# A change to a kernel

A Trainium2 kernel in Tile. Each change is traced through the code before it is run; then its result is given, and at the end why.

## The inputs

From the reference program:

~~~python
D_MODEL = 4096
BATCH = 1
SEQ = 256
DEPTH = 1
D_MIX = D_MODEL
HEAD_DIM = 128
W_A = 3 * D_MIX // 8
W_B = 5 * D_MIX // 16
W_C = D_MIX - W_A - W_B
H_A = W_A // HEAD_DIM
H_B = W_B // HEAD_DIM
CONV_WIDTH = 31
CHUNK = 128
POOL_WINDOWS = (2, 4, 8, 16)
N_POOL_GROUPS = len(POOL_WINDOWS)
C_GROUP = W_C // N_POOL_GROUPS
EPS = 1e-6
COL_WIDTHS = (W_A, W_A, W_A, W_B, W_B, W_B, W_C, W_C)
P_IN = 3 * W_A + 3 * W_B + 2 * W_C
SPLITS = (W_A, 2 * W_A, 3 * W_A, 3 * W_A + W_B, 3 * W_A + 2 * W_B, 3 * W_A + 3 * W_B, 3 * W_A + 3 * W_B + W_C)
kernel_name = "hybrid_conv_gmlp_pool_parallel_heads"
_first_inputs = setup_inputs
_narrow_inputs = setup_inputs
_drawn_inputs = setup_inputs
def setup_inputs(seed: int = 0) -> dict:
    key = jax.random.key(seed)
    ks = jax.random.split(key, 20)
    f32 = jnp.float32
    nrm = lambda k, shape, scale: jax.random.normal(k, shape, f32) * scale
    return {
        "x": nrm(ks[0], (BATCH, SEQ, D_MODEL), 1.0),
        "norm_g": 1.0 + nrm(ks[1], (DEPTH, D_MODEL), 0.02),
        "w_in": nrm(ks[2], (DEPTH, D_MODEL, P_IN), D_MODEL ** -0.5),
        "conv_w": nrm(ks[3], (DEPTH, CONV_WIDTH, W_A), CONV_WIDTH ** -0.5),
        "conv_b": nrm(ks[4], (DEPTH, W_A), 0.02),
        "a_ln_g": 1.0 + nrm(ks[5], (DEPTH, W_A), 0.02),
        "a_ln_b": nrm(ks[6], (DEPTH, W_A), 0.02),
        "a_pw": nrm(ks[7], (DEPTH, W_A, W_A), W_A ** -0.5),
        "b_ln_g": 1.0 + nrm(ks[8], (DEPTH, W_B), 0.02),
        "b_ln_b": nrm(ks[9], (DEPTH, W_B), 0.02),
        "b_ws": nrm(ks[10], (DEPTH, H_B, CHUNK, CHUNK), CHUNK ** -0.5),
        "b_bias": 1.0 + nrm(ks[11], (DEPTH, H_B, CHUNK), 0.02),
        "c_w": nrm(ks[12], (DEPTH, N_POOL_GROUPS, C_GROUP, C_GROUP), C_GROUP ** -0.5),
        "c_scale": 1.0 + nrm(ks[13], (DEPTH, W_C), 0.1),
        "w_out": nrm(ks[14], (DEPTH, D_MIX, D_MODEL), D_MIX ** -0.5),
        "final_g": 1.0 + nrm(ks[15], (D_MODEL,), 0.02),
    }
def setup_inputs(seed=0):
    import zlib
    import numpy as np
    out = dict(_first_inputs(seed))
    spreads = {}
    factors = {'norm_g': 4.441,
     'conv_b': 33.108,
     'a_ln_g': 64.0,
     'a_ln_b': 64.0,
     'b_ln_g': 44.379,
     'b_ln_b': 40.729,
     'b_bias': 31.315,
     'final_g': 7.997,
     'c_scale': 4.339}
    for name, (base, spread) in spreads.items():
        noise = np.random.default_rng([zlib.crc32(name.encode()), seed]).standard_normal(out[name].shape)
        drawn = base * np.exp(spread * noise) if base else spread * noise
        out[name] = __import__('jax').numpy.asarray(drawn.astype(out[name].dtype))
    for name, factor in factors.items():
        out[name] = (out[name] * factor).astype(out[name].dtype)
    return out
def setup_inputs(seed=0):
    out = dict(_narrow_inputs(seed))
    wider = {'a_ln_g': 8.74,
     'a_ln_b': 9.02,
     'b_ln_g': 5.36,
     'b_ln_b': 5.35,
     'b_bias': 5.15,
     'c_scale': 5.21,
     'final_g': 3.18}
    for name, times in wider.items():
        mean = out[name].mean()
        out[name] = (mean + times * (out[name] - mean)).astype(out[name].dtype)
    return out
def setup_inputs(seed=0):
    import zlib
    import numpy as np
    out = dict(_drawn_inputs(seed))
    spreads = {}
    factors = {}
    for name, (base, spread) in spreads.items():
        noise = np.random.default_rng([zlib.crc32(name.encode()), seed]).standard_normal(out[name].shape)
        drawn = base * np.exp(spread * noise) if base else spread * noise
        out[name] = __import__('jax').numpy.asarray(drawn.astype(out[name].dtype))
    for name, factor in factors.items():
        out[name] = (out[name] * factor).astype(out[name].dtype)
    return out
~~~

## The kernel

This version passes the check below. Parts that the changes do not touch are left out, as marked.

~~~python
from collections import deque
from contextlib import ExitStack
import numpy as np
import concourse.bass as bass
import concourse.tile as tile
from concourse import mybir
from concourse._compat import with_exitstack
F32 = mybir.dt.float32
F32R = mybir.dt.float32r
AF = mybir.ActivationFunctionType
ALU = mybir.AluOpType
PSUM = bass.MemoryType.PSUM
P = 128
D = 4096
S = 256
W_A, W_B, W_C = 1536, 1280, 1280
TA, TB, TC = W_A // P, W_B // P, W_C // P
KT = D // P
TAPS = 31
PAD = TAPS - 1
CPAD = 16
POOL_WINDOWS = (2, 4, 8, 16)
EPS = 1e-6
GELU_C = 0.044715
# ... lines 25 to 42 stand in the diff
C_BLOCKS = {0: [0, 1, 2], 1: [0, 1, 2], 2: [0, 1, 2, 3, 4], 3: [2, 3, 4], 4: [2, 3, 4]}
C_PIECES = [[0, 1], [2], [3, 4]]
PN = 0
PCW = PN + KT
PCB = PCW + TA * TAPS
PLG = PCB + TA
PLB = PLG + TA
PCS = PLB + TA
NPAR = PCS + TC
@with_exitstack
def trunk(ctx: ExitStack, tc: tile.TileContext, x, xt, params, w1, wv, w2, w_pw, w_c, w_o, wst, bbias, blg, blb, fg, out):
    nc = tc.nc
    const = ctx.enter_context(tc.tile_pool(name="const", bufs=1))
    acts = ctx.enter_context(tc.tile_pool(name="acts", bufs=1))
    wpool = ctx.enter_context(tc.tile_pool(name="wpool", bufs=1))
    tmp = ctx.enter_context(tc.tile_pool(name="tmp", bufs=1))
    ps_acc = ctx.enter_context(tc.tile_pool(name="ps_acc", bufs=6, space=PSUM))
# ... lines 60 to 74 stand in the diff
        hi, lo, use = pending.popleft()
        use(hi, lo)
    def feed(hi, lo, use):
        pending.append((hi, lo, use))
        if len(pending) > AHEAD:
            use_next()
    def drain():
        while pending:
            use_next()
    class Source:
        def __init__(self, ap):
            self.ap, self.at = ap, 0
        def load(self, n):
            t = wpool.tile([P, 2048], F32, tag="raw", name="w_raw", bufs=4)
            src = self.ap[self.at : self.at + P * n].rearrange("(p n) -> p n", p=P)
            nc.sync.dma_start(out=t[:, :n], in_=src)
            self.at += P * n
            return t
    def split(raw):
        n = raw.shape[-1]
        hi = wpool.tile([P, SUB], F32R, tag="hi", name="w_hi", bufs=3)
        lo = wpool.tile([P, SUB], F32R, tag="lo", name="w_lo", bufs=3)
# ... lines 97 to 103 stand in the diff
            raw = source.load(per * width)
            for j in range(0, per, nk):
                hi, lo = split(raw[:, j * width : (j + nk) * width])
                feed(
                    hi.rearrange("p (k w) -> p k w", k=nk),
# ... lines 109 to 126 stand in the diff
    r_tok = const.tile([P, 2], F32, name="r_tok")
    r_bc = const.tile([P, S], F32, name="r_bc")
    def small(name, shape, bufs=2):
        return tmp.tile(shape, F32, tag=name, name=name, bufs=bufs)
    def rsqrt(out_ap, a, n, tag):
        s = small(f"{tag}_s", [P, n], 1)
        nc.scalar.activation(out=s, in_=a, func=AF.Sqrt)
        y = small(f"{tag}_y", [P, n], 1)
        nc.vector.reciprocal(out=y, in_=s)
        nc.vector.tensor_tensor(out=s, in0=y, in1=y, op=ALU.mult)
        nc.vector.tensor_tensor(out=s, in0=s, in1=a, op=ALU.mult)
        nc.vector.tensor_scalar(out=s, in0=s, scalar1=-0.5, scalar2=1.5, op0=ALU.mult, op1=ALU.add)
        nc.vector.tensor_tensor(out=out_ap, in0=y, in1=s, op=ALU.mult)
# ... lines 140 to 145 stand in the diff
        nc.sync.dma_start(out=raw[:, : n * S], in_=src)
        for j in range(n):
            k = k0 + j
            t = act_tile()
            g = par[:, PN + k : PN + k + 1]
            piece = raw[:, j * S : (j + 1) * S]
            nc.scalar.activation(out=t[:, :S], in_=piece, func=AF.Copy, scale=g)
            nc.vector.scalar_tensor_tensor(
# ... lines 154 to 185 stand in the diff
            f, l = first and i == 0, last and i == len(rhs) - 1
            if not f:
                nc.tensor.matmul(ps[:, S:], lhsT=lo[:, i, w], rhs=a[:, :S], start=False, stop=False)
            nc.tensor.matmul(ps, lhsT=hi[:, i, w], rhs=a, start=f, stop=l and not f)
            if f:
                nc.tensor.matmul(ps[:, S:], lhsT=lo[:, i, w], rhs=a[:, :S], start=False, stop=l)
    def sum_halves(ps):
# ... lines 193 to 198 stand in the diff
        acc = {}
        def use(k0, nk, hi, lo):
            for i, item in enumerate(group):
                if k0 == 0:
                    acc[i] = ps_acc.tile([P, 512], F32, name="ps_acc")
                stationary_tile(acc[i], i, range(k0, k0 + nk), hi, lo, rhs[k0 : k0 + nk], k0 == 0, k0 + nk == n_k)
                if k0 + nk == n_k:
                    evacuate(item, acc.pop(i))
            if done:
                done(k0 + nk)
        stream(source, n_k, P * len(group), use)
    mid_ctx = ExitStack()
    mid = mid_ctx.enter_context(tc.tile_pool(name="mid", bufs=1))
    h_a = mid.tile([P, TA, PAD + S], F32, tag="m1", name="h_a")
    c_a = mid.tile([P, TA, S], F32, name="c_a")
# ... lines 214 to 220 stand in the diff
    def sigmoid_of(z, **kw):
        s = small("s", [P, S], 3)
        nc.scalar.activation(out=s, in_=z, func=AF.Sigmoid, **kw)
# ... lines 224 to 269 stand in the diff
        "a_glu": post_glu,
        "b_u": post_u,
        "b_gate": post_b_gate,
        "c_in": post_c_in,
        "c_gate": post_c_gate,
        "a_gate": post_a_gate,
# ... lines 276 to 284 stand in the diff
                    src = h_a[:, m, j : j + S]
                    if j == 0:
                        nc.vector.tensor_scalar(
                            out=c_a[:, m], in0=src, scalar1=w, scalar2=par[:, PCB + m : PCB + m + 1], op0=ALU.mult, op1=ALU.add
                        )
                    else:
# ... lines 291 to 297 stand in the diff
        return ps[:, :S]
# ... lines 299 to 376 stand in the diff
            for c in range(2):
                nc.tensor.matmul(
                    ps[:, c * P : (c + 1) * P],
                    lhsT=v[:, c, h * P : (h + 1) * P],
                    rhs=ws_sb[:, 0, h * P : (h + 1) * P],
# ... lines 382 to 396 stand in the diff
            halves = [(0, P, (m * P) // 320)]
            if (m * P) // 320 != (m * P + P - 1) // 320:
                halves = [(0, 64, (m * P) // 320), (64, P, (m * P + 64) // 320)]
            src = c[:, m]
            sums = [src]
            for lvl in range(max(g for _, _, g in halves) + 1):
                step = 1 << lvl
# ... lines 404 to 410 stand in the diff
                        w = POOL_WINDOWS[g]
                        fix = small("fix", [P, CPAD], 2)
                        nc.vector.tensor_tensor(
                            out=fix[p0:p1, : w - 1], in0=s[p0:p1, CPAD : CPAD + w - 1], in1=recip[p0:p1, : w - 1], op=ALU.mult
                        )
                        nc.vector.tensor_tensor(
                            out=c[p0:p1, m, CPAD : CPAD + w - 1],
                            in0=fix[p0:p1, : w - 1],
                            in1=c[p0:p1, m, CPAD : CPAD + w - 1],
                            op=ALU.subtract,
                        )
                        nc.vector.scalar_tensor_tensor(
                            out=c[p0:p1, m, CPAD + w - 1 :],
                            in0=s[p0:p1, CPAD + w - 1 :],
                            scalar=1.0 / w,
                            in1=c[p0:p1, m, CPAD + w - 1 :],
# ... lines 427 to 433 stand in the diff
    def first_group():
        group = first[0]
        acc = [ps_acc.tile([P, 512], F32, name="ps_acc") for _ in group]
        def use(k0, nk, hi, lo):
            for i, item in enumerate(group):
                stationary_tile(acc[i], i, None, hi, lo, xhl[k0 : k0 + nk], k0 == 0, k0 + nk == KT)
                if k0 + nk == KT:
                    evacuate_in(item, acc[i])
        at = 2
        for k0 in range(0, KT, 4):
            raw = src_w1.load(2048)
            if at < KT:
                n = min(4 if at < 8 else 8, KT - at)
                load_xt(at, n)
                at += n
            for j in (0, 2):
                hi, lo = split(raw[:, j * 512 : (j + 2) * 512])
                feed(
                    hi.rearrange("p (k w) -> p k w", k=2),
# ... lines 453 to 462 stand in the diff
    nc.sync.dma_start(out=ws_sb[:, 0], in_=wst)
    nc.sync.dma_start(out=ws_sb[:, 1], in_=bbias.partition_broadcast(P))
    ws3 = ws_sb[:, 0].rearrange("q (h p) -> q h p", p=P)
    nc.gpsimd.affine_select(
        out=ws3, in_=ws3, compare_op=ALU.is_ge, fill=0.0, base=0, pattern=[[0, TB], [1, P]], channel_multiplier=-1
    )
    def rows_product(ps, c, hi, lo, act, i, w0, w, f, l):
        th, tl = slice(c * P, (c + 1) * P), slice(S + c * P, S + (c + 1) * P)
        ws = slice(w0, w0 + w)
# ... lines 472 to 478 stand in the diff
            for c in range(2):
                if k0 == 0:
                    acc.append(ps_acc.tile([P, 512], F32, name="ps_acc"))
                for i in range(nk):
                    k = k0 + i
# ... lines 484 to 524 stand in the diff
        for piece in C_PIECES:
            blocks = [(k, m) for m in piece for k in C_BLOCKS[m]]
            raw = src_c.load(len(blocks) * P)
            hi, lo = split(raw[:, : len(blocks) * P])
            def use(hi, lo, piece=piece, half=half):
                at = 0
                for m in piece:
                    ks = C_BLOCKS[m]
                    ps = ps_acc.tile([P, 512], F32, name="ps_acc")
                    hb = hi[:, at * P : (at + len(ks)) * P].rearrange("p (k w) -> p k w", w=P)
                    lb = lo[:, at * P : (at + len(ks)) * P].rearrange("p (k w) -> p k w", w=P)
                    stationary_tile(ps, 0, None, hb, lb, [d_hl[5 * half + k] for k in ks], True, True)
# ... lines 537 to 542 stand in the diff
                        scalar=par[:, PCS + mm : PCS + mm + 1],
                        in1=late["c_gate"][:, mm],
                        op0=ALU.mult,
# ... lines 546 to 560 stand in the diff
    xn = outp.tile([P, 2, D], F32, name="xn")
    fg_bc = outp.tile([P, D], F32, name="fg_bc")
    ssq = outp.tile([P, 2, 8], F32, name="ssq")
    nc.sync.dma_start(out=fg_bc, in_=fg.partition_broadcast(P))
    y_hl = yb + yc + ya
    src_o = Source(w_o)
    def evacuate_out(c, ps, c0, w):
        z = xn[:, c, c0 : c0 + w]
        nc.vector.tensor_tensor(out=z, in0=ps[:, :w], in1=z, op=ALU.add)
        nc.scalar.activation(out=ps[:, :w], in_=z, func=AF.Square, accum_out=ssq[:, c, c0 // 512 : c0 // 512 + 1])
        nc.vector.tensor_tensor(out=z, in0=z, in1=fg_bc[:, c0 : c0 + w], op=ALU.mult)
    for c0 in range(0, D, 512):
        nc.sync.dma_start(out=xn[:, :, c0 : c0 + 512], in_=x[:, c0 : c0 + 512].rearrange("(c p) d -> p c d", p=P))
        project_rows(src_o, y_hl, c0, 512, evacuate_out)
    drain()
    for c in range(2):
        a = small("fin_a", [P, 1], 2)
        nc.vector.tensor_reduce(out=a, in_=ssq[:, c], axis=mybir.AxisListType.X, op=ALU.add)
        nc.vector.tensor_scalar(out=a, in0=a, scalar1=1.0 / D, scalar2=EPS, op0=ALU.mult, op1=ALU.add)
        r = small("fin_r", [P, 1], 2)
        rsqrt(r, a, 1, f"rf{c}")
        for q in range(4):
            z = xn[:, c, q * 1024 : (q + 1) * 1024]
            if q % 2:
                nc.scalar.activation(out=z, in_=z, func=AF.Copy, scale=r)
            else:
                nc.vector.tensor_scalar(out=z, in0=z, scalar1=r, scalar2=None, op0=ALU.mult)
            nc.sync.dma_start(out=out[c * P : (c + 1) * P, q * 1024 : (q + 1) * 1024], in_=z)
def _blocks(w, width, per):
    k = w.shape[0] // P
    return w.reshape(k // per, per, P, width).transpose(0, 2, 1, 3).reshape(-1)
def _stationary(w, groups):
    return [_blocks(np.concatenate([w[:, c : c + P] for _, _, c in g], axis=1), P * len(g), 2048 // (P * len(g))) for g in groups]
def _layout(inputs):
    a = {k: np.asarray(v) for k, v in inputs.items()}
    x = np.ascontiguousarray(a["x"][0])
    xt = x.T.reshape(KT, P, S)
    pieces, at = [], 0
    for n in [2, 4, 4] + [8] * 4:
        n = min(n, KT - at)
        if n > 0:
            pieces.append(xt[at : at + n].transpose(1, 0, 2).reshape(-1))
            at += n
    def cols(v):
        return v.reshape(-1, P).T
    params = np.concatenate(
        [
            cols(a["norm_g"][0]),
            a["conv_w"][0].reshape(TAPS, TA, P).transpose(2, 1, 0).reshape(P, TA * TAPS),
            cols(a["conv_b"][0]),
            cols(a["a_ln_g"][0]),
            cols(a["a_ln_b"][0]),
            cols(a["c_scale"][0]),
        ],
        axis=1,
    )
    w_in, w_out, pw, cw = a["w_in"][0], a["w_out"][0], a["a_pw"][0], a["c_w"][0]
    cblocks = []
    for half in range(2):
        full = np.zeros((640, 640), cw.dtype)
        for g in range(2):
            full[g * 320 : (g + 1) * 320, g * 320 : (g + 1) * 320] = cw[2 * half + g]
        for piece in C_PIECES:
            b = [full[k * P : (k + 1) * P, m * P : (m + 1) * P] for m in piece for k in C_BLOCKS[m]]
            cblocks.append(np.concatenate(b, axis=1).reshape(-1))
    order = np.concatenate([np.arange(W_A, D), np.arange(W_A)])
    w_o = w_out[order]
    return {
        "x": x,
        "xt": np.concatenate(pieces),
        "params": np.ascontiguousarray(params),
        "w1": np.concatenate(_stationary(w_in, groups_of(FIRST))),
        "wv": np.concatenate([_blocks(w_in[:, V_COL + c0 : V_COL + c0 + w], w, 2048 // w) for c0, w in V_CHUNKS]),
        "w2": np.concatenate(_stationary(w_in, groups_of(REST))),
        "w_pw": np.concatenate([_blocks(pw[:, g : g + 512], 512, 4) for g in range(0, W_A, 512)]),
        "w_c": np.concatenate(cblocks),
        "w_o": np.concatenate([_blocks(w_o[:, c : c + 512], 512, 4) for c in range(0, D, 512)]),
        "wst": np.ascontiguousarray(a["b_ws"][0].transpose(2, 0, 1).reshape(P, TB * P)),
        "bbias": np.ascontiguousarray(a["b_bias"][0].reshape(-1)),
        "blg": np.ascontiguousarray(a["b_ln_g"][0]),
# ... lines 641 to 643 left out
def kernel(**inputs):
    import concourse.bacc as _bacc
    from concourse.bass_utils import run_bass_kernel_spmd as _run
    nc = _bacc.Bacc("TRN2", target_bir_lowering=False, num_devices=1)
    arrays, args = {}, []
    for name, a in _layout(inputs).items():
        arrays[f"in_{name}_dram"] = a
        args.append(nc.dram_tensor(f"in_{name}_dram", a.shape, mybir.dt.from_np(a.dtype), kind="ExternalInput").ap())
    args.append(nc.dram_tensor("out_0_dram", (S, D), F32, kind="ExternalOutput").ap())
# ... lines 653 to 655 left out
    return r.results[0]["out_0_dram"].reshape(1, S, D)
~~~

## The check

Each version is built for the chip and then run in the instruction-level simulator with its race detector on. The run must end, and the outputs must be finite and agree with the reference within bounds. A version can fail by a data race, a semaphore race, a deadlock, NaN or inf, wrong values, a read of memory that it has not written, or a refusal by the build. The simulator fills memory that was never written with NaN and refuses most reads of bytes that still belong to an earlier tile. Tile gives a tile its slot at its first write; tiles of one tag take their slots in the order in which the code first writes them, while other ready work may be reordered; a deadlock over slots is found when the kernel is built.

## Change 1, to the kernel above

~~~diff
--- before.py
+++ after.py
@@ -25,18 +25,18 @@
 GELU_S = 1.5957691216057308
 SUB = 1024
 OFF = np.cumsum([0, W_A, W_A, W_A, W_B, W_B, W_B, W_C, W_C])
-FIRST = [("a_val", int(OFF[0]), TA), ("a_glu", int(OFF[1]), TA)]
+FIRST = [(n, int(OFF[i]) + m * P, 4, m) for m in range(0, TA, 4) for n, i in (("a_val", 0), ("a_glu", 1))]
 V_COL = int(OFF[4])
 V_CHUNKS = [(0, 512), (512, 512), (1024, 256)]
 REST = [
-    ("b_u", int(OFF[3]), TB),
-    ("b_gate", int(OFF[5]), TB),
-    ("c_in", int(OFF[6]), TC),
-    ("c_gate", int(OFF[7]), TC),
-    ("a_gate", int(OFF[2]), TA),
+    ("b_u", int(OFF[3]), TB, 0),
+    ("b_gate", int(OFF[5]), TB, 0),
+    ("c_in", int(OFF[6]), TC, 0),
+    ("c_gate", int(OFF[7]), TC, 0),
+    ("a_gate", int(OFF[2]), TA, 0),
 ]
 def tiles_of(sections):
-    return [(name, m, col + m * P) for name, col, n in sections for m in range(n)]
+    return [(name, first + i, col + i * P) for name, col, n, first in sections for i in range(n)]
 def groups_of(sections):
     t = tiles_of(sections)
     return [t[i : i + 4] for i in range(0, len(t), 4)]
@@ -60,15 +60,43 @@
     ps_aux = ctx.enter_context(tc.tile_pool(name="ps_aux", bufs=2, space=PSUM))
     def f32(ap):
         return ap.bitcast(F32)
-    beside = deque()
-    def run_beside(n):
-        while n > 0 and beside:
-            try:
-                n -= next(beside[0]) or 1
-            except StopIteration:
-                beside.popleft()
-    def finish_beside():
-        run_beside(1 << 30)
+    CREDIT = 1300
+    urgent, slow = deque(), deque()
+    credit, clock, asleep = [0], [0], {}
+    def step(q, task):
+        try:
+            n = next(task)
+            if n < 0:
+                asleep[task] = clock[0] - n
+            else:
+                credit[0] -= n
+        except StopIteration:
+            q.remove(task)
+    def run_one():
+        for q in (urgent, slow):
+            for task in q:
+                if asleep.get(task, 0) <= clock[0]:
+                    step(q, task)
+                    return True
+                if q is urgent:
+                    break
+        return False
+    def run_beside():
+        clock[0] += 1
+        credit[0] = min(credit[0] + CREDIT, 2 * CREDIT)
+        while credit[0] > 0 and run_one():
+            pass
+    def finish(task):
+        while task in slow:
+            step(slow, task)
+    def finish_all():
+        while urgent or slow:
+            clock[0] += 1
+            run_one()
+    def ew(n, mode=1):
+        return int(65 + n / 0.96 / mode)
+    E = ew(S)
+    WAIT = -3
     AHEAD = 2
     pending = deque()
     def use_next():
@@ -97,7 +125,7 @@
         nc.scalar.copy(out=hi[:, :n], in_=raw)
         nc.vector.tensor_tensor(out=lo[:, :n], in0=raw, in1=f32(hi[:, :n]), op=ALU.subtract)
         return hi, lo
-    def stream(source, n_k, width, use, beside_n=3):
+    def stream(source, n_k, width, use):
         nk = SUB // width
         per = 2 * nk
         for k0 in range(0, n_k, per):
@@ -109,18 +137,12 @@
                     lo.rearrange("p (k w) -> p k w", k=nk),
                     lambda h, l, k=k0 + j: use(k, nk, h, l),
                 )
-                run_beside(beside_n)
+                run_beside()
     par = const.tile([P, NPAR], F32, name="par")
     nc.sync.dma_start(out=par[:, :KT], in_=params[:, :KT])
-    xsrc = []
     src_w1 = Source(w1)
     ones = const.tile([P, P], F32, name="ones")
     nc.gpsimd.memset(ones, 1.0)
-    ident = const.tile([P, P], F32, name="ident")
-    nc.gpsimd.memset(ident, 0.0)
-    nc.gpsimd.affine_select(
-        out=ident, in_=ident, compare_op=ALU.not_equal, fill=1.0, base=0, pattern=[[-1, P]], channel_multiplier=1
-    )
     recip = const.tile([P, CPAD], F32, name="recip")
     for t in range(CPAD):
         nc.gpsimd.memset(recip[:, t : t + 1], 1.0 / (t + 1))
@@ -140,6 +162,15 @@
     def act_tile():
         return acts.tile([P, 2 * S], F32R, tag="act", name="act", bufs=KT)
     xhl = []
+    xsq = small("gb", [P, 2 * S], 2)
+    def add_squares(raw, n):
+        for j in range(0, n, 2):
+            piece = raw[:, j * S : (j + 2) * S]
+            if len(xhl) == n and j == 0:
+                nc.vector.tensor_copy(out=xsq, in_=piece)
+            else:
+                nc.vector.tensor_tensor(out=xsq, in0=xsq, in1=piece, op=ALU.add)
+            yield ew(2 * S)
     def load_xt(k0, n):
         raw = wpool.tile([P, 2048], F32, tag="raw", name="x_raw", bufs=4)
         src = xt[k0 * P * S : (k0 + n) * P * S].rearrange("(p n) -> p n", p=P)
@@ -154,32 +185,29 @@
                 out=t[:, S:], in0=piece, scalar=g, in1=f32(t[:, :S]), op0=ALU.mult, op1=ALU.subtract
             )
             xhl.append(t)
+        nc.scalar.activation(out=raw[:, : n * S], in_=raw[:, : n * S], func=AF.Square)
+        urgent.append(add_squares(raw, n))
     def to_act(src):
         t = act_tile()
         nc.scalar.copy(out=t[:, :S], in_=src)
         nc.vector.tensor_tensor(out=t[:, S:], in0=src, in1=f32(t[:, :S]), op=ALU.subtract)
         return t
     def token_factors():
-        ssq = small("ssq_x", [P, 2, 2], 1)
+        nc.vector.tensor_tensor(out=xsq[:, :S], in0=xsq[:, :S], in1=xsq[:, S:], op=ALU.add)
+        ps = ps_aux.tile([P, 512], F32, name="ps_aux")
+        nc.tensor.matmul(ps[:, :S], lhsT=ones, rhs=xsq[:, :S], start=True, stop=True)
+        pt = ps_aux.tile([P, 512], F32, name="ps_aux")
         for c in range(2):
-            for h in range(2):
-                raw = wpool.tile([P, 2048], F32, tag="raw", name="x_rows", bufs=4)
-                nc.sync.dma_start(out=raw, in_=x[c * P : (c + 1) * P, h * 2048 : (h + 1) * 2048])
-                nc.scalar.activation(out=raw, in_=raw, func=AF.Square, accum_out=ssq[:, c, h : h + 1])
-                yield
-        a = small("a_x", [P, 2], 1)
-        nc.vector.tensor_tensor(out=a, in0=ssq[:, :, 0], in1=ssq[:, :, 1], op=ALU.add)
-        nc.vector.tensor_scalar(out=a, in0=a, scalar1=1.0 / D, scalar2=EPS, op0=ALU.mult, op1=ALU.add)
-        rsqrt(r_tok, a, 2, "rx")
-        yield 3
-        diag = small("q", [P, 2, P], 2)
-        for c in range(2):
-            nc.vector.tensor_scalar(out=diag[:, c], in0=ident, scalar1=r_tok[:, c : c + 1], scalar2=None, op0=ALU.mult)
-        yield 9
-        ps = ps_aux.tile([P, 512], F32, name="ps_aux")
-        nc.tensor.matmul(ps[:, :S], lhsT=ones, rhs=diag.rearrange("p c t -> p (c t)"), start=True, stop=True)
-        yield 9
-        nc.scalar.copy(out=r_bc, in_=ps[:, :S])
+            nc.tensor.matmul(pt[:, c : c + 1], lhsT=xsq[:, c * P : (c + 1) * P], rhs=ones[:, :1], start=True, stop=True)
+        yield WAIT
+        a = small("ln_mu", [P, S], 1)
+        nc.scalar.activation(out=a, in_=ps[:, :S], func=AF.Copy, scale=1.0 / D, bias=EPS)
+        at = small("a_x", [P, 2], 1)
+        nc.scalar.activation(out=at, in_=pt[:, :2], func=AF.Copy, scale=1.0 / D, bias=EPS)
+        yield -1
+        rsqrt(r_bc, a, S, "ra")
+        rsqrt(r_tok, at, 2, "rv")
+        yield 6 * E
     def stationary_tile(ps, m, ks, hi, lo, rhs, first, last):
         for i, a in enumerate(rhs):
             w = slice(m * P, (m + 1) * P)
@@ -193,6 +221,7 @@
         t = small("t", [P, S], 4)
         nc.scalar.copy(out=t, in_=ps[:, S:])
         nc.vector.tensor_tensor(out=t, in0=ps[:, :S], in1=t, op=ALU.add)
+        credit[0] -= E
         return t
     def project(source, rhs, group, evacuate, done=None):
         n_k = len(rhs)
@@ -214,7 +243,7 @@
     u_b = mid.tile([P, TB, S], F32, name="u_b")
     v = mid.tile([P, 2, W_B], F32, tag="m2", name="v")
     ws_sb = mid.tile([P, 2, W_B], F32, tag="m3", name="ws_sb")
-    late = {}
+    late, tasks = {}, {}
     nc.gpsimd.memset(h_a[:, :, :PAD], 0.0)
     def times_r(t, o):
         nc.vector.tensor_tensor(out=o, in0=t, in1=r_bc, op=ALU.mult)
@@ -224,46 +253,55 @@
         return s
     def post_val(m, t):
         times_r(t, h_a[:, m, PAD:])
-        yield
+        yield E
     def post_glu(m, t):
         times_r(t, t)
         s = sigmoid_of(t)
-        yield
+        yield E
         nc.vector.tensor_tensor(out=h_a[:, m, PAD:], in0=h_a[:, m, PAD:], in1=s, op=ALU.mult)
-        yield
+        yield E
     def gelu_into(o, z, n):
         q = small("q", [P, n], 2)
         s = small("sg", [P, n], 2)
         nc.scalar.activation(out=q, in_=z, func=AF.Square)
-        yield
+        yield 0
         nc.vector.tensor_scalar(out=q, in0=q, scalar1=GELU_C, scalar2=1.0, op0=ALU.mult, op1=ALU.add)
         nc.vector.tensor_tensor(out=q, in0=q, in1=z, op=ALU.mult)
-        yield
+        yield ew(n, 2) + ew(n)
         nc.scalar.activation(out=s, in_=q, func=AF.Sigmoid, scale=GELU_S)
-        yield
+        yield 0
         nc.vector.tensor_tensor(out=o, in0=z, in1=s, op=ALU.mult)
-        yield
+        yield ew(n)
     def post_u(m, t):
         times_r(t, t)
-        yield
+        yield E
         yield from gelu_into(u_b[:, m], t, S)
     def silu_into(o, t):
         times_r(t, t)
-        yield
         s = sigmoid_of(t)
-        yield
+        yield E
         nc.vector.tensor_tensor(out=o, in0=t, in1=s, op=ALU.mult)
-        yield
+        yield E
     def post_b_gate(m, t):
         yield from silu_into(t, t)
         nc.vector.tensor_tensor(out=u_b[:, m], in0=u_b[:, m], in1=t, op=ALU.mult)
-        yield
+        yield E
     def post_c_in(m, t):
+        if "c" not in late:
+            finish(tasks["mix"])
+            late["c"] = mid.tile([P, TC, CPAD + S], F32, tag="m2", name="c_in")
+            late["c_gate"] = mid.tile([P, TC, S], F32, tag="m3", name="c_gate")
+            nc.gpsimd.memset(late["c"][:, :, :CPAD], 0.0)
         times_r(t, late["c"][:, m, CPAD:])
-        yield
+        yield E
+        if m == TC - 1:
+            tasks["pool"] = pool_c()
+            slow.append(tasks["pool"])
     def post_c_gate(m, t):
         yield from silu_into(late["c_gate"][:, m], t)
     def post_a_gate(m, t):
+        if "a_gate" not in late:
+            late["a_gate"] = mid.tile([P, TA, S], F32, tag="m1", name="a_gate")
         yield from silu_into(late["a_gate"][:, m], t)
     POST = {
         "a_val": post_val,
@@ -276,9 +314,11 @@
     }
     def evacuate_in(item, ps):
         name, m, _ = item
-        beside.append(POST[name](m, sum_halves(ps)))
-    def conv_a():
-        for m0 in range(0, TA, 2):
+        urgent.append(POST[name](m, sum_halves(ps)))
+        if name == "a_glu" and m % 4 == 3:
+            slow.append(conv_a(m - 3))
+    def conv_a(first):
+        for m0 in (first, first + 2):
             for j in range(TAPS):
                 for m in (m0, m0 + 1):
                     w = par[:, PCW + m * TAPS + j : PCW + m * TAPS + j + 1]
@@ -291,7 +331,10 @@
                         nc.vector.scalar_tensor_tensor(
                             out=c_a[:, m], in0=src, scalar=w, in1=c_a[:, m], op0=ALU.mult, op1=ALU.add
                         )
-                    yield
+                yield 2 * E
+        if first + 4 == TA:
+            tasks["norm_a"] = norm_a()
+            slow.append(tasks["norm_a"])
     def over_channels(acc):
         ps = ps_aux.tile([P, 512], F32, name="ps_aux")
         nc.tensor.matmul(ps[:, :S], lhsT=ones, rhs=acc, start=True, stop=True)
@@ -299,78 +342,79 @@
     def norm_a():
         acc = small("ln_acc", [P, S], 1)
         nc.vector.tensor_tensor(out=acc, in0=c_a[:, 0], in1=c_a[:, 1], op=ALU.add)
-        yield
+        yield E
         for m in range(2, TA):
             nc.vector.tensor_tensor(out=acc, in0=acc, in1=c_a[:, m], op=ALU.add)
-            yield
-        yield 9
+            yield E
+        yield WAIT
         ps = over_channels(acc)
-        yield 9
+        yield WAIT
         mu = small("ln_mu", [P, S], 1)
         nc.scalar.activation(out=mu, in_=ps, func=AF.Copy, scale=1.0 / W_A)
-        yield
+        yield E
         acc2 = small("ln_acc", [P, S], 1)
         for m in range(TA):
             nc.vector.tensor_tensor(out=c_a[:, m], in0=c_a[:, m], in1=mu, op=ALU.subtract)
-            yield
+            yield E
             s = acc2 if m == 0 else small("s", [P, S], 3)
             nc.scalar.activation(out=s, in_=c_a[:, m], func=AF.Square)
+            yield E
             if m:
-                yield
                 nc.vector.tensor_tensor(out=acc2, in0=acc2, in1=s, op=ALU.add)
-            yield
-        yield 9
+        yield WAIT
         ps = over_channels(acc2)
-        yield 9
+        yield WAIT
         a = small("ln_mu", [P, S], 1)
         nc.scalar.activation(out=a, in_=ps, func=AF.Copy, scale=1.0 / W_A, bias=EPS)
+        yield E
         rs = small("ln_rs", [P, S], 1)
         rsqrt(rs, a, S, "ra")
-        yield 4
+        yield 6 * E
         for m in range(TA):
             g, b = par[:, PLG + m : PLG + m + 1], par[:, PLB + m : PLB + m + 1]
             z = c_a[:, m]
             nc.vector.tensor_tensor(out=z, in0=z, in1=rs, op=ALU.mult)
-            yield
             nc.vector.tensor_scalar(out=z, in0=z, scalar1=g, scalar2=b, op0=ALU.mult, op1=ALU.add)
             s = sigmoid_of(z)
-            yield
+            yield E + ew(S, 2)
             nc.vector.tensor_tensor(out=z, in0=z, in1=s, op=ALU.mult)
-            yield
+            yield E
     def evacuate_v(c, ps, c0, w):
         z = v[:, c, c0 : c0 + w]
         nc.scalar.activation(out=z, in_=ps[:, :w], func=AF.Copy, scale=r_tok[:, c : c + 1])
-        beside.append(gelu_into(z, z, w))
+        urgent.append(gelu_into(z, z, w))
+        if c == 1 and c0 + w == W_B:
+            urgent.append(start_norm_v())
+    def start_norm_v():
+        yield 0
+        slow.appendleft(norm_v())
     def norm_v():
         stats = small("bn", [P, 2, len(V_CHUNKS), nc.vector.BN_STATS_DIM], 1)
         mv = small("bn_mv", [P, 2, 2], 1)
         for c in range(2):
             for i, (c0, w) in enumerate(V_CHUNKS):
                 nc.vector.bn_stats(out=stats[:, c, i], in_=v[:, c, c0 : c0 + w])
-                yield 2
+                yield ew(w)
             nc.vector.bn_aggr(out=mv[:, c], in_=stats[:, c])
-            yield
+            yield E // 4
         a = small("bn_a", [P, 2], 1)
         nc.vector.tensor_scalar(out=a, in0=mv[:, :, 1], scalar1=EPS, scalar2=None, op0=ALU.add)
         rs = small("bn_rs", [P, 2], 1)
         rsqrt(rs, a, 2, "rv")
-        yield 4
-        gb = {}
+        yield WAIT
         for c0, w in V_CHUNKS:
+            gb = {}
             for name, src in (("g", blg), ("b", blb)):
                 t = small("gb", [P, 512], 2)
                 nc.sync.dma_start(out=t[:, :w], in_=src[c0 : c0 + w].partition_broadcast(P))
                 gb[name] = t[:, :w]
+            yield 0
             for c in range(2):
                 z = v[:, c, c0 : c0 + w]
-                nc.vector.tensor_scalar(
-                    out=z, in0=z, scalar1=mv[:, c, 0:1], scalar2=rs[:, c : c + 1], op0=ALU.subtract, op1=ALU.mult
-                )
-                yield
-                nc.vector.tensor_tensor(out=z, in0=z, in1=gb["g"], op=ALU.mult)
-                yield 2
-                nc.vector.tensor_tensor(out=z, in0=z, in1=gb["b"], op=ALU.add)
-                yield 2
+                nc.vector.scalar_tensor_tensor(out=z, in0=z, scalar=mv[:, c, 0:1], in1=gb["g"], op0=ALU.subtract, op1=ALU.mult)
+                yield ew(w)
+                nc.vector.scalar_tensor_tensor(out=z, in0=z, scalar=rs[:, c : c + 1], in1=gb["b"], op0=ALU.mult, op1=ALU.add)
+                yield ew(w)
     def mix_b():
         for h in range(TB):
             ps = ps_aux.tile([P, 512], F32, name="ps_aux")
@@ -382,15 +426,14 @@
                     start=True,
                     stop=True,
                 )
-            t = small("t", [P, S], 4)
-            yield 3
+            t = small("m", [P, S], 1)
+            yield -2
             for c in range(2):
                 nc.vector.tensor_tensor(
                     out=t[:, c * P : (c + 1) * P], in0=ps[:, c * P : (c + 1) * P], in1=ws_sb[:, 1, h * P : (h + 1) * P], op=ALU.add
                 )
-            yield 2
             nc.vector.tensor_tensor(out=u_b[:, h], in0=u_b[:, h], in1=t, op=ALU.mult)
-            yield
+            yield 2 * E + 65
     def pool_c():
         c = late["c"]
         for m in range(TC):
@@ -404,7 +447,7 @@
                 s = small(f"win{lvl % 2}", [P, CPAD + S], 1)
                 nc.vector.tensor_tensor(out=s[:, step:], in0=sums[-1][:, step:], in1=sums[-1][:, : CPAD + S - step], op=ALU.add)
                 nc.gpsimd.memset(s[:, :step], 0.0)
-                yield
+                yield E
                 sums.append(s)
                 for p0, p1, g in halves:
                     if g == lvl:
@@ -427,7 +470,7 @@
                             op0=ALU.mult,
                             op1=ALU.subtract,
                         )
-                        yield 2
+                        yield E + 150
     src_wv, src_w2 = Source(wv), Source(w2)
     load_xt(0, 2)
     first = groups_of(FIRST)
@@ -453,10 +496,10 @@
                     lo.rearrange("p (k w) -> p k w", k=2),
                     lambda h, l, k=k0 + j: use(k, 2, h, l),
                 )
-                run_beside(3)
+                run_beside()
             if k0 == 16:
                 nc.sync.dma_start(out=par[:, KT:], in_=params[:, KT:])
-                beside.append(token_factors())
+        urgent.append(token_factors())
     first_group()
     for group in first[1:]:
         project(src_w1, xhl, group, evacuate_in)
@@ -472,7 +515,7 @@
         nc.tensor.matmul(ps[:, :w], lhsT=act[:, th], rhs=hi[:, i, ws], start=f, stop=False)
         nc.tensor.matmul(ps[:, :w], lhsT=act[:, th], rhs=lo[:, i, ws], start=False, stop=False)
         nc.tensor.matmul(ps[:, :w], lhsT=act[:, tl], rhs=hi[:, i, ws], start=False, stop=l)
-    def project_rows(source, rhs, c0, w, evacuate, beside_n=3):
+    def project_rows(source, rhs, c0, w, evacuate):
         acc = []
         n_k = len(rhs)
         def use(k0, nk, hi, lo):
@@ -484,41 +527,32 @@
                     rows_product(acc[c], c, hi, lo, rhs[k], i, 0, w, k == 0, k == n_k - 1)
                 if k0 + nk == n_k:
                     evacuate(c, acc[c], c0, w)
-        stream(source, n_k, w, use, beside_n)
+        stream(source, n_k, w, use)
     for c0, w in V_CHUNKS:
         project_rows(src_wv, xhl, c0, w, evacuate_v)
-    def later(*gens):
-        for g in gens:
-            yield from g()
+    hl = {}
+    def convert(k_done):
+        while len(hl) < k_done:
+            i = len(hl)
+            if i < TC:
+                if i == 0:
+                    finish(tasks["pool"])
+                hl[i] = to_act(late["c"][:, i, CPAD:])
+            elif i < TC + TA:
+                if i == TC:
+                    finish(tasks["norm_a"])
+                hl[i] = to_act(c_a[:, i - TC])
+            else:
+                hl[i] = to_act(u_b[:, i - TC - TA])
+            credit[0] -= E
     rest = groups_of(REST)
-    ready = {}
-    queue_b = deque()
     for gi, group in enumerate(rest):
-        names = {n for n, _, _ in group}
-        if gi == 1:
-            beside.append(later(norm_v, conv_a, norm_a))
-        if "c_in" in names and "c" not in late:
-            pass
-        ready[gi] = names
-        if gi == 5:
-            drain()
-            finish_beside()
-            beside.append(mix_b())
-            drain()
-            finish_beside()
-            late["c"] = mid.tile([P, TC, CPAD + S], F32, tag="m2", name="c_in")
-            late["c_gate"] = mid.tile([P, TC, S], F32, tag="m3", name="c_gate")
-            nc.gpsimd.memset(late["c"][:, :, :CPAD], 0.0)
-            late["a_gate"] = mid.tile([P, TA, S], F32, tag="m1", name="a_gate")
-        if gi == 9:
-            beside.append(pool_c())
-        last = gi == len(rest) - 1
-        project(src_w2, xhl, group, evacuate_in)
+        if gi == 3:
+            tasks["mix"] = mix_b()
+            slow.append(tasks["mix"])
+        project(src_w2, xhl, group, evacuate_in, convert if gi == len(rest) - 1 else None)
     drain()
-    finish_beside()
-    d_hl = [to_act(late["c"][:, m, CPAD:]) for m in range(TC)]
-    h_hl = [to_act(c_a[:, m]) for m in range(TA)]
-    yb = [to_act(u_b[:, m]) for m in range(TB)]
+    d_hl, h_hl, yb = [[hl[i] for i in r] for r in (range(TC), range(TC, TC + TA), range(TC + TA, KT))]
     yc, ya = [], []
     src_c = Source(w_c)
     for half in range(2):
@@ -537,6 +571,7 @@
                     at += len(ks)
                     mm = 5 * half + m
                     t = sum_halves(ps)
+                    credit[0] -= E
                     nc.vector.scalar_tensor_tensor(
                         out=late["c_gate"][:, mm],
                         in0=t,
@@ -546,15 +581,21 @@
                         op1=ALU.mult,
                     )
             feed(hi, lo, use)
+            run_beside()
     def evacuate_pw(m, ps):
         t = sum_halves(ps)
         nc.vector.tensor_tensor(out=late["a_gate"][:, m], in0=late["a_gate"][:, m], in1=t, op=ALU.mult)
+    def convert_c():
+        for m in range(TC):
+            yc.append(to_act(late["c_gate"][:, m]))
+            yield E
     src_pw = Source(w_pw)
     for g0 in range(0, TA, 4):
         project(src_pw, h_hl, list(range(g0, g0 + 4)), evacuate_pw)
         if g0 == 0:
-            yc += [to_act(late["c_gate"][:, m]) for m in range(TC)]
+            slow.append(convert_c())
     drain()
+    finish_all()
     ya += [to_act(late["a_gate"][:, m]) for m in range(TA)]
     mid_ctx.close()
     outp = ctx.enter_context(tc.tile_pool(name="outp", bufs=1))
~~~

### Trace

1. The diff, in order.
- `FIRST`, `REST`, `tiles_of`: sections gain a fourth field, and a_val and a_glu alternate in fours.
- Scheduler: `beside` becomes `urgent` and `slow`, with a credit, a clock and sleeping tasks.
- `stream` calls `run_beside()`; `ident` and `xsrc` go.
- `xsq = small("gb", [P, 2 * S], 2)`, `add_squares`, and an in-place Square of `raw` in `load_xt`.
- `token_factors`: ones-matmuls on `xsq` into two `ps_aux` tiles, tags `ln_mu`, `a_x`, `ra`, `rv`.
- `post_*`, `gelu_into`: new yields; `late` tiles (tags m1, m2, m3) are made inside the posts.
- `conv_a(first)`, `norm_a`, `norm_v`, `mix_b` (tag `m`) and `pool_c`: requeued; `norm_v` is fused.
- `convert` fills `hl`; `convert_c` fills `yc`; `finish_all` precedes the last conversion.

2. Sections. `FIRST` is (a_val, OFF[0], 4, 0), (a_glu, OFF[1], 4, 0), (a_val, OFF[0]+512, 4, 4) and so on. `tiles_of` gives `first + i` and `col + i * P`, so the third section's first tile is (a_val, 4, OFF[0]+512). Six groups of four result, 24 tiles as before. `REST` has 10+10+10+10+12 = 52 tiles, 13 groups. `_layout` calls the same `groups_of(FIRST)`, so weights and program agree. Closed.

3. `run_one`. It steps the head of `urgent` if awake; if that head sleeps, `break` leads to `slow`, where sleeping tasks are skipped. It returns straight after `step`, so removal from the deque does not disturb the iteration. Among urgent tasks only `token_factors` yields negative values, and `slow` is empty until a_glu tile 3 is evacuated. Closed.

4. `xsq`: who writes it first? `add_squares` contains `yield`, so calling it in `urgent.append(add_squares(raw, n))` runs none of its body. Its test is
`if len(xhl) == n and j == 0: nc.vector.tensor_copy(out=xsq, in_=piece)`
and it is evaluated when the generator is first stepped. Is `len(xhl)` still 2 then, for the task from `load_xt(0, 2)`?

5. By hand. `load_xt(0, 2)` appends two tiles, len(xhl) = 2, and queues task T0 with n = 2. No `run_beside` stands inside `load_xt`'s printed end or between it and `first_group()`. In `first_group`, at = 2. Trip k0 = 0: `raw = src_w1.load(2048)`, then `if at < KT` holds, n = min(4, 30) = 4, and `load_xt(2, 4)` runs: len(xhl) = 6, task T1 with n = 4 is queued. Only afterwards comes `for j in (0, 2)`, with `split`, `feed` and the first `run_beside()`. `feed` with one pending entry uses nothing.

6. First `run_beside()`: clock 1, credit min(0 + 1300, 2600) = 1300. T0 is stepped: len(xhl) = 6, n = 2, so the test is false. The else arm is emitted:
`nc.vector.tensor_tensor(out=xsq, in0=xsq, in1=piece, op=ALU.add)`.
Its cost is ew(512) = int(65 + 533.3) = 598, credit 702. T0 ends, and T1 starts in the same call with len(xhl) = 6 against n = 4: false again.

7. Could a later task take the copy arm? Trip k0 = 4 loads n = 4 (len 10), k0 = 8 loads 8 (len 18), then 26, then 32 with n = min(8, 6) = 6. `xhl` never shrinks, and from the first stepping on its length is at least 6. A task with n = 6 exists only at length 32, and n = 8 only from 18. The copy is therefore never emitted, whatever the credit does.

8. Does anything else initialise `xsq`? It is made by `small("gb", ...)` just after `xhl = []`. Every printed use is in `add_squares` or `token_factors`; no memset names it. The other users of tag `gb` are the `t` tiles of `norm_v`, first written much later. So the slot is given at the very instruction that reads `in0=xsq`, and no earlier tile has filled it. That read finds bytes that were never written, which the simulator holds as NaN. The sums would carry it through the ones-matmul, `r_bc` and `r_tok` into every branch. This is a certain fault, and no Tile reordering can supply the missing write.

9. `token_factors` otherwise. `ps[:, :S]` with lhsT `ones` gives each token's sum on all partitions; `pt[:, c : c + 1]` puts sums on token partitions. The Trainium skill's page "PSUM — Partial Sum Buffer" says that a starting matmul clears written-bits over the bank without clearing data, so the second column's start leaves the first column's finished sum. All operands are fp32 and legal. It is queued at the end of `first_group`, while the use of k = 30 is still pending, so the posts come behind it and `r_bc` is emitted before `times_r`. Closed apart from the bad input.

10. Raw tiles. Four slots of tag `raw`; the squares are read by `add_squares` soon after each load, at about two 598-credit steps per call and two calls per trip. The largest piece needs four. No backlog that would block the slots is seen.

11. Order of `slow`. `conv_a(m - 3)` is queued after the glu posts enter `urgent`, which go first. `norm_v` is put at the left before `mix_b` joins at gi = 3. Its cost is about 9400 credits, and groups 0 to 2 of `REST` offer 48 calls of 1300, so it is done before `mix_b` reads `v`. `mix_b` multiplies `u_b`, which commutes with the gate product; heads 8 and 9 get their gelu write from urgent tasks queued within the first calls of group 3, before `mix_b` reaches them in `slow` or by `finish`.

12. Reused mid tags. `post_c_in` calls `finish(tasks["mix"])` before `c` takes m2 and `c_gate` takes m3. `a_gate` takes m1 from `h_a`: three convolutions cost 3 × 62 × 662, about 123000 credits, against more than 250 calls before group 10. That leaves room even with the urgent posts. Closed by count.

13. `convert` builds `hl` in order 0 to 31 as `k_done` grows, waiting on `pool` and `norm_a`. Each `to_act` takes a slot of tag `act` after the last use of the matching x tile has been emitted, since `done(k0 + nk)` follows the matmuls. `finish_all` completes `convert_c` before `yc` is used. Closed.

14. Weighing. The scheduling, tags and layout hold as far as traced. The one certain fault is met first of all: the lazily evaluated `len(xhl) == n` is never true, so the first access to `xsq` reads unwritten memory. The forecast is a failure as a read of never-written memory; the same fault might instead be reported as NaN on the way.

Verdict before the run: it reads memory that it has not written, or goes out of bounds (chance of passing: 4 in 100).

### Result

The version read memory that it had not written, or went out of bounds.

~~~text
RuntimeError: Attempt to read data for sbuf tensor gb_96 (id: 11) accessed memory that's uninitialized
~~~

## Trying a fix

Steps 4 to 8 found it: `gb_96` is `xsq` by its tag, and the uninitialized read is `in0=xsq`, since `len(xhl) == n` is judged at stepping. A repair can fix the choice of first task at queueing; passing `k0 == 0` does that and keeps the copy.

~~~diff
--- before.py
+++ after.py
@@ -164,8 +164,8 @@
     xhl = []
     xsq = small("gb", [P, 2 * S], 2)
-    def add_squares(raw, n):
+    def add_squares(raw, n, fresh):
         for j in range(0, n, 2):
             piece = raw[:, j * S : (j + 2) * S]
-            if len(xhl) == n and j == 0:
+            if fresh and j == 0:
                 nc.vector.tensor_copy(out=xsq, in_=piece)
             else:
@@ -187,5 +187,5 @@
             xhl.append(t)
         nc.scalar.activation(out=raw[:, : n * S], in_=raw[:, : n * S], func=AF.Square)
-        urgent.append(add_squares(raw, n))
+        urgent.append(add_squares(raw, n, k0 == 0))
     def to_act(src):
         t = act_tile()
~~~

Only `load_xt(0, 2)` has `k0 == 0`, and its task heads `urgent`, so one `tensor_copy` fills all 512 columns of `xsq` before any add. Each yield keeps its cost, so the order of tasks, the slots and the space stay as in the version that built. What remains is a fault later in the run that the early stop hid, in the fused `norm_v` or in the order of `slow`; the counts in the trace speak against it. Chance of passing: 88 in 100.

The patched version passed the check.

The patched version passed. The run confirms that the first write of `xsq` was all that was missing and that no second fault shows in the simulator; it was not run on a chip. The patch cures the fault, adds no order and gives up no part of the change. The argument `k0 == 0` and the new test work only together. The code shows no other place with the same slip.

## Why change 1 failed

The deciding rule is Python's: a generator's body, its tests included, runs when it is stepped, not when it is created. It comes from the language and the code.

Before the change the squares of `x` had no running sum that needed a first write: `token_factors` squared each `x_rows` tile with `accum_out` into its own column of `ssq`.

A chip would meet the fault too (not run): the emitted program adds the squares onto whatever SBUF held, and that enters `r_bc` and `r_tok`.

The trace in hindsight. Steps 4 to 8 decided it and hold: the lazy test, then 6 against 2 at the first stepping, then the list of later lengths, which recounts correctly. The counts in steps 6, 11 and 12 also hold: 598 and 702 credits, 48 calls, 62 steps of 662 per convolution, and the "more than 250 calls", which come to 264 from the end of the second group to group 10.

The patched version keeps the queues, the reused tags m1, m2 and m3, the `ps_aux` columns and `convert`, so its pass bears out the closings of steps 9 to 13 for the simulator. Step 10, "No backlog that would block the slots is seen", was an estimate rather than a full count; the pass supports it. No second fault was named, and none showed.

To carry over. When a change moves work into a generator that a queue steps later, evaluate each test in its body with the state at the time it is stepped, not at the append. Check above all the test that chooses between initialising and accumulating.
